# A change to a kernel

A Trainium2 kernel in Tile. Each change is traced through the code before it is run; then its result is given, and at the end why.

## The reference

~~~python
import jax, jax.numpy as jnp
from jax import lax
import numpy as np
D_MODEL = 1024
BATCH = 1
SEQ = 2048
DEPTH = 1
MIX_WIDTH = D_MODEL
HEAD_DIM = 64
ATTN_WIDTH = MIX_WIDTH // 2
ATTN_HEADS = ATTN_WIDTH // HEAD_DIM
SGU_WIDTH = MIX_WIDTH - ATTN_WIDTH
SGU_GROUP_DIM = 64
SGU_GROUPS = SGU_WIDTH // SGU_GROUP_DIM
SGU_CHUNK = 128
DILATED_PATTERNS = ((128, 1), (512, 4), (2048, 16))
BLOCK_Q = 128
ROPE_THETA = 500000.0
ROT_DIM = HEAD_DIM // 4
ROT_HALF = ROT_DIM // 2
D_FF = ((8 * D_MODEL // 3 + 255) // 256) * 256
IN_PROJ_WIDTH = 3 * ATTN_WIDTH + 2 * SGU_WIDTH
RMS_EPS = 1e-6
LN_EPS = 1e-5
kernel_name = "hymba_dilated_attn_gmlp_sandwich_block"
def rms_norm(x, gain):
    xf = x.astype(jnp.float32)
    y = xf * lax.rsqrt(jnp.mean(xf * xf, axis=-1, keepdims=True) + RMS_EPS)
    return (y * gain.astype(jnp.float32)).astype(x.dtype)
def layer_norm(x, gain, bias):
    xf = x.astype(jnp.float32)
    mu = jnp.mean(xf, axis=-1, keepdims=True)
    xc = xf - mu
    y = xc * lax.rsqrt(jnp.mean(xc * xc, axis=-1, keepdims=True) + LN_EPS)
    return (y * gain.astype(jnp.float32) + bias.astype(jnp.float32)).astype(x.dtype)
def partial_rotary(x, positions):
    inv_freq = ROPE_THETA ** (-jnp.arange(0, ROT_DIM, 2, dtype=jnp.float32) / ROT_DIM)
    ang = positions.astype(jnp.float32)[:, :, None, None] * inv_freq
    cos, sin = jnp.cos(ang), jnp.sin(ang)
    xf = x.astype(jnp.float32)
    x1 = xf[..., :ROT_HALF]
    x2 = xf[..., ROT_HALF:ROT_DIM]
    out = jnp.concatenate([x1 * cos - x2 * sin, x2 * cos + x1 * sin, xf[..., ROT_DIM:]], axis=-1)
    return out.astype(x.dtype)
def dilated_window_attention(q, k, v, window, dilation):
    B, H, S, Dh = q.shape
    L = S // dilation
    W = window // dilation
    nblk = -(-L // BLOCK_Q)
    Lp = nblk * BLOCK_Q
    def strided(t):
        return t.reshape(B, H, L, dilation, Dh).transpose(0, 1, 3, 2, 4)
    qs, ks, vs = strided(q), strided(k), strided(v)
    qs = jnp.pad(qs, ((0, 0), (0, 0), (0, 0), (0, Lp - L), (0, 0)))
    kv_pad = ((0, 0), (0, 0), (0, 0), (W, Lp - L), (0, 0))
    kp = jnp.pad(ks, kv_pad)
    vp = jnp.pad(vs, kv_pad)
    blk = jnp.arange(nblk)[:, None]
    col = jnp.arange(BLOCK_Q + W)[None, :]
    idx = blk * BLOCK_Q + col
    kb = kp[:, :, :, idx]
    vb = vp[:, :, :, idx]
    qb = qs.reshape(B, H, dilation, nblk, BLOCK_Q, Dh)
    scale = 1.0 / np.sqrt(HEAD_DIM)
    s = jnp.einsum('bhrnqd,bhrnkd->bhrnqk', qb, kb,
                   preferred_element_type=jnp.float32) * scale
    row = jnp.arange(BLOCK_Q)[:, None]
    dist = row + W - jnp.arange(BLOCK_Q + W)[None, :]
    key_pos = jnp.arange(nblk)[:, None, None] * BLOCK_Q + jnp.arange(BLOCK_Q + W)[None, None, :] - W
    mask = (dist >= 0)[None] & (dist <= W)[None] & (key_pos >= 0)
    s = jnp.where(mask, s, jnp.finfo(jnp.float32).min)
    m = jnp.max(s, axis=-1, keepdims=True)
    p = jnp.exp(s - m)
    denom = jnp.sum(p, axis=-1, keepdims=True)
    o = jnp.einsum('bhrnqk,bhrnkd->bhrnqd', p, vb.astype(jnp.float32)) / denom
    lse = (m + jnp.log(denom))[..., 0]
    o = o.reshape(B, H, dilation, Lp, Dh)[:, :, :, :L]
    lse = lse.reshape(B, H, dilation, Lp)[:, :, :, :L]
    o = o.transpose(0, 1, 3, 2, 4).reshape(B, H, S, Dh)
    lse = lse.transpose(0, 1, 3, 2).reshape(B, H, S)
    return o, lse
def dilated_mixture_attention(q, k, v):
    outs, lses = [], []
    for window, dilation in DILATED_PATTERNS:
        o, lse = dilated_window_attention(q, k, v, window, dilation)
        outs.append(o)
        lses.append(lse)
    wts = jax.nn.softmax(jnp.stack(lses, axis=0), axis=0)
    o = jnp.sum(wts[..., None] * jnp.stack(outs, axis=0), axis=0)
    return o.astype(q.dtype)
def spatial_gating(u, v, ln_gain, ln_bias, w_spatial, b_spatial):
    B, S, _ = u.shape
    u = jax.nn.gelu(u, approximate=False)
    v = layer_norm(jax.nn.gelu(v, approximate=False), ln_gain, ln_bias)
    vc = v.reshape(B, S // SGU_CHUNK, SGU_CHUNK, SGU_GROUPS, SGU_GROUP_DIM)
    causal = jnp.tril(jnp.ones((SGU_CHUNK, SGU_CHUNK), dtype=bool))
    w = jnp.where(causal[None], w_spatial, 0.0).astype(v.dtype)
    mixed = jnp.einsum('gij,bnjgc->bnigc', w, vc) + b_spatial.T[:, :, None].astype(v.dtype)
    return u * mixed.reshape(B, S, SGU_WIDTH)
def setup_inputs(seed: int = 0) -> dict:
    key = jax.random.key(seed)
    ks = jax.random.split(key, 20)
    f32 = jnp.float32
    def nrm(k, shape, scale):
        return jax.random.normal(k, shape, f32) * scale
    def gain(k, width):
        return 1.0 + 0.05 * jax.random.normal(k, (DEPTH, width), f32)
    x = jax.random.normal(ks[0], (BATCH, SEQ, D_MODEL), f32)
    offsets = jax.random.randint(ks[1], (BATCH, 1), 0, 4096, dtype=jnp.int32)
    positions = (jnp.arange(SEQ, dtype=jnp.int32)[None, :] + offsets).astype(jnp.int32)
    return {
        "x": x,
        "positions": positions,
        "pre_mix_norm": gain(ks[2], D_MODEL),
        "w_in": nrm(ks[3], (DEPTH, D_MODEL, IN_PROJ_WIDTH), D_MODEL ** -0.5),
        "sgu_ln_gain": gain(ks[4], SGU_WIDTH),
        "sgu_ln_bias": nrm(ks[5], (DEPTH, SGU_WIDTH), 0.02),
        "sgu_w_spatial": nrm(ks[6], (DEPTH, SGU_GROUPS, SGU_CHUNK, SGU_CHUNK), 0.5 * SGU_CHUNK ** -0.5),
        "sgu_b_spatial": 1.0 + nrm(ks[7], (DEPTH, SGU_GROUPS, SGU_CHUNK), 0.1),
        "attn_out_norm": gain(ks[8], ATTN_WIDTH),
        "sgu_out_norm": gain(ks[9], SGU_WIDTH),
        "w_out": nrm(ks[10], (DEPTH, MIX_WIDTH, D_MODEL), MIX_WIDTH ** -0.5),
        "post_mix_norm": gain(ks[11], D_MODEL),
        "pre_ffn_norm": gain(ks[12], D_MODEL),
        "w_gate": nrm(ks[13], (DEPTH, D_MODEL, D_FF), D_MODEL ** -0.5),
        "w_up": nrm(ks[14], (DEPTH, D_MODEL, D_FF), D_MODEL ** -0.5),
        "w_down": nrm(ks[15], (DEPTH, D_FF, D_MODEL), D_FF ** -0.5),
        "post_ffn_norm": gain(ks[16], D_MODEL),
    }
def reference(x, positions, pre_mix_norm, w_in, sgu_ln_gain, sgu_ln_bias, sgu_w_spatial,
              sgu_b_spatial, attn_out_norm, sgu_out_norm, w_out, post_mix_norm,
              pre_ffn_norm, w_gate, w_up, w_down, post_ffn_norm):
    B, S, _ = x.shape
    for l in range(DEPTH):
        h = rms_norm(x, pre_mix_norm[l])
        proj = h @ w_in[l]
        q, k, v_a, u, v_s = jnp.split(
            proj, [ATTN_WIDTH, 2 * ATTN_WIDTH, 3 * ATTN_WIDTH, 3 * ATTN_WIDTH + SGU_WIDTH], axis=-1)
        q = partial_rotary(q.reshape(B, S, ATTN_HEADS, HEAD_DIM), positions).transpose(0, 2, 1, 3)
        k = partial_rotary(k.reshape(B, S, ATTN_HEADS, HEAD_DIM), positions).transpose(0, 2, 1, 3)
        v_a = v_a.reshape(B, S, ATTN_HEADS, HEAD_DIM).transpose(0, 2, 1, 3)
        attn = dilated_mixture_attention(q, k, v_a)
        attn = attn.transpose(0, 2, 1, 3).reshape(B, S, ATTN_WIDTH)
        sgu = spatial_gating(u, v_s, sgu_ln_gain[l], sgu_ln_bias[l],
                             sgu_w_spatial[l], sgu_b_spatial[l])
        mixed = jnp.concatenate([rms_norm(attn, attn_out_norm[l]),
                                 rms_norm(sgu, sgu_out_norm[l])], axis=-1)
        y = mixed @ w_out[l]
        x = x + rms_norm(y, post_mix_norm[l])
        h = rms_norm(x, pre_ffn_norm[l])
        f = (jax.nn.silu(h @ w_gate[l]) * (h @ w_up[l])) @ w_down[l]
        x = x + rms_norm(f, post_ffn_norm[l])
    return x
_drawn_inputs = setup_inputs
def setup_inputs(seed=0):
    import zlib
    import numpy as np
    out = dict(_drawn_inputs(seed))
    spreads = {}
    factors = {'sgu_ln_gain': 6.077, 'sgu_ln_bias': 32.533}
    for name, (base, spread) in spreads.items():
        noise = np.random.default_rng([zlib.crc32(name.encode()), seed]).standard_normal(out[name].shape)
        drawn = base * np.exp(spread * noise) if base else spread * noise
        out[name] = __import__('jax').numpy.asarray(drawn.astype(out[name].dtype))
    for name, factor in factors.items():
        out[name] = (out[name] * factor).astype(out[name].dtype)
    return out
~~~

## The kernel

This version passes the check below. Parts that the changes do not touch are left out, as marked.

~~~python
from contextlib import ExitStack
from itertools import islice
import numpy as np
import concourse.bass as bass
import concourse.tile as tile
from concourse import mybir
from concourse.masks import make_identity
F32 = mybir.dt.float32
F32R = mybir.dt.float32r
I32 = mybir.dt.int32
AF = mybir.ActivationFunctionType
ALU = mybir.AluOpType
PSUM = bass.MemoryType.PSUM
DRAM = bass.MemoryType.DRAM
P = 128
SEQ = 2048
DM = 1024
NM = 4
TB = 512
NH = 8
HD = 64
DFF = 2816
NFF = DFF // P
KT = DM // P
NEG = -1.0e30
RMS_EPS = 1e-6
LN_EPS = 1e-5
PI = float(np.float32(3.1415925))
def _two_pi_parts(bits, n):
    rest, parts = 2.0 * np.pi, []
    for _ in range(n):
        e = np.floor(np.log2(rest))
        q = 2.0 ** (e - bits + 1)
        part = np.floor(rest / q) * q
        parts.append(float(part))
        rest -= part
    return parts + [float(np.float32(rest))]
def shape_constants():
    i = np.arange(P)
    d = i[None, :] - i[:, None]
    ln2 = 8.0 * np.log(2.0)
    def logmul(dl):
        m = ((dl >= 0) & (dl <= 128)).astype(int) + ((dl >= 0) & (dl % 4 == 0)).astype(int)
        return np.where(m == 0, NEG, np.where(m == 1, 0.0, ln2))
    m0, m1, m2 = (logmul(d + 128 * k) for k in range(3))
    q = np.arange(256)
    r, nq, ii = q // 64, (q // 32) % 2, q % 32
    dt = nq[None, :] * 128 + 4 * ii[None, :] + r[None, :] - i[:, None]
    p1 = np.where((dt >= 0) & (dt <= 128), 0.0, NEG)
    tril = (i[None, :] <= i[:, None]).astype(np.float64)
    freq = np.float32(500000.0) ** (-np.arange(0, 16, 2, dtype=np.float32) / np.float32(16))
    fcol = np.repeat(freq, 16)[:, None]
    return np.ascontiguousarray(
        np.concatenate([m2, m2, m1, m2, m0, m0, m1, p1, tril, fcol], axis=1).astype(np.float32))
W_RAW = 4
HP_W = 1000
HP_E = 1000
HP_Q = 200
HP_O = 100
HP_P = -20
LATE_TAIL = 4
WARM = 24
W_KEPT = 4
SU_AT = 1
XR = 2
PV_LAG = 1
GATE_LAG = 1
PV_BUF = 3
R1 = 1.2
R2 = 1.1
W_SPL = 4
C_S4A = 0
C_S4B = 512
C_P1 = 896
C_TRIL = 1152
C_FREQ = 1280
C_W = 1281
class Body:
    def __init__(self, tc, ctx, t):
        self.tc, self.nc, self.ctx, self.t = tc, tc.nc, ctx, t
        self.const = ctx.enter_context(tc.tile_pool(name="const", bufs=1))
        self.dram = ctx.enter_context(tc.tile_pool(name="scr", bufs=1, space=DRAM))
        self.psd = ctx.enter_context(tc.tile_pool(name="psd", bufs=4, space=PSUM))
        self.psq = ctx.enter_context(tc.tile_pool(name="psq", bufs=2, space=PSUM))
        self.psv = ctx.enter_context(tc.tile_pool(name="psv", bufs=2, space=PSUM))
        self.wp = ctx.enter_context(tc.tile_pool(name="wp", bufs=1))
        self.tiny = ctx.enter_context(tc.tile_pool(name="tiny", bufs=1))
        d = self.dram
        self.kT = [[d.tile([512, TB], F32, name=f"kT{m}_{s}") for s in range(2)] for m in range(NM)]
        self.qT = [[d.tile([512, TB], F32, name=f"qT{m}_{s}") for s in range(2)] for m in range(NM)]
        self.vD = [d.tile([NH, TB, P], F32, name=f"vD{m}") for m in range(NM)]
        self.wc = [[[d.tile([P, 512], F32, name=f"wc{c}_{k}_{s}") for s in range(2)] for k in range(KT)]
                   for c in range(5)]
        self.seen = [False] * 5
        self.h = [None] * NM
        self.su = {}
        self.r0 = [None] * NM
        self.r1 = [None] * NM
        self.fD = [d.tile([NFF, P, TB], F32, name=f"fD{m}") for m in range(NM)]
        self.aT = [d.tile([4, P, TB], F32, name=f"aT{m}") for m in range(NM)]
        self.sT = [d.tile([4, P, TB], F32, name=f"sT{m}") for m in range(NM)]
        self.x1 = [d.tile([TB, DM], F32, name=f"x1_{m}") for m in range(NM)]
        self.rA = [d.tile([2 * TB], F32, name=f"rA{x}") for x in range(2)]
    def dma(self, out, in_):
        if out.dtype == F32R:
            out = out.bitcast(F32)
        if in_.dtype == F32R:
            in_ = in_.bitcast(F32)
        self.nc.sync.dma_start(out, in_)
    def rstd(self, ss, n, inv_n, eps, name, parts=P):
        v = self.nc.vector
        a = self.tiny.tile([parts, n], F32, name=name + "_a", tag="rs_a", bufs=3, padded_shape=[P, 32])
        y = self.tiny.tile([parts, n], F32, name=name + "_y", tag="rs_y", bufs=6, padded_shape=[P, 32])
        w = self.tiny.tile([parts, n], F32, name=name + "_w", tag="rs_w", bufs=3, padded_shape=[P, 32])
        v.tensor_scalar(a, ss, inv_n, eps, ALU.mult, ALU.add)
        v.tensor_scalar(y.bitcast(I32), a.bitcast(I32), 1, None, ALU.logical_shift_right)
        v.tensor_scalar(y.bitcast(I32), y.bitcast(I32), -1, 0x5F3759DF, ALU.mult, ALU.add)
        for _ in range(3):
            v.scalar_tensor_tensor(w, y, -0.5, y, ALU.mult, ALU.mult)
            v.tensor_tensor(w, w, a, ALU.mult)
            v.scalar_tensor_tensor(y, w, 1.5, y, ALU.add, ALU.mult)
        return y
    def wtile(self, src, perm=False, shape=None, save=None, pool=None, bufs=None):
        nc = self.nc
        pool, bufs = (pool, bufs) if pool else (self.wp, W_SPL)
        raw = self.wp.tile([P, 512], F32, name="w_raw", tag="w_raw", bufs=W_RAW)
        hi = pool.tile([P, 512], F32R, name="w_hi", tag="w_hi", bufs=bufs)
        lo = pool.tile([P, 512], F32R, name="w_lo", tag="w_lo", bufs=bufs)
        dst = raw if shape is None else raw.rearrange("p (a b) -> p a b", a=shape)
        self.dma(dst, src)
        if perm:
            rv = raw.rearrange("p (h a d) -> p a h d", h=8, a=8)
            hv = hi.rearrange("p (a h d) -> p a h d", h=8, a=8)
            lv = lo.rearrange("p (a h d) -> p a h d", h=8, a=8)
        else:
            rv, hv, lv = raw, hi, lo
        with self.tc.high_priority(HP_W):
            nc.scalar.copy(hv, rv)
            nc.vector.tensor_tensor(lv, rv, hv.bitcast(F32), ALU.subtract)
        if save is not None:
            self.dma(save[0], hi)
            self.dma(save[1], lo)
        return hi, lo
    def wcached(self, saved):
        nc = self.nc
        hi = self.wp.tile([P, 512], F32R, name="w_hi", tag="w_hi", bufs=W_SPL)
        lo = self.wp.tile([P, 512], F32R, name="w_lo", tag="w_lo", bufs=W_SPL)
        self.dma(hi, saved[0])
        self.dma(lo, saved[1])
        return hi, lo
    def group(self, nk, load, mms, evac, tail=2):
        nc = self.nc
        banks = [self.psd.tile([P, 512], F32, name="d", tag="d") for _ in range(4)]
        def emit(k, w, b):
            ops = mms(k, w, b)
            for j, (lhsT, rhs) in enumerate(ops):
                nc.tensor.matmul(banks[b], lhsT, rhs, start=(k == 0 and j == 0),
                                 stop=(k == nk - 1 and j == len(ops) - 1))
        for k in range(nk - tail):
            w = load(k)
            for b in range(4):
                emit(k, w, b)
            yield
        ws = [load(k) for k in range(nk - tail, nk)]
        for b in range(4):
            for k in range(nk - tail, nk):
                emit(k, ws[k - nk + tail], b)
            with self.tc.high_priority(HP_E):
                evac(b, banks[b])
            yield
    def setup(self, pool):
        nc = self.nc
        c = self.const
        self.ident = c.tile([P, P], F32, name="ident")
        make_identity(nc, self.ident)
        self.su_pool = pool
    def setup_gains(self):
        nc, t, c, pool = self.nc, self.t, self.const, self.su_pool
        self.gT = c.tile([P, 40], F32, name="gT")
        gl = pool.tile([40, P], F32, name="gl")
        for off, name, n in ((0, "pre_mix_norm", 8), (8, "attn_out_norm", 4), (12, "sgu_out_norm", 4),
                             (16, "pre_ffn_norm", 8)):
            self.dma(gl[off:off + n], t[name].rearrange("o (k p) -> (o k) p", p=P))
        self.dma(gl[24:32], t["sgu_b_spatial"][0])
        ps = self.psq.tile([P, 512], F32, name="qk", tag="qk")
        nc.tensor.transpose(ps[:, 0:32], gl[0:32], self.ident[0:32, 0:32])
        nc.scalar.copy(self.gT[:, 0:32], ps[:, 0:32])
    def consts(self, pool):
        self.cst = self.const.tile([P, C_TRIL], F32, name="cst")
        self.cs0 = pool.tile([P, C_W - C_TRIL], F32, name="cs0")
        self.dma(self.cs0, self.t["consts"][:, C_TRIL:C_W])
    def trig(self, pool):
        nc, t, v = self.nc, self.t, self.nc.vector
        pi = pool.tile([P, P], I32, name="pos_i")
        for i in range(8):
            self.dma(pi[16 * i:16 * i + 16], t["positions"].rearrange("o (g t) -> (o g) t", t=P))
        a = pool.tile([P, P], F32, name="ang")
        k = pool.tile([P, P], F32, name="ang_k")
        v.tensor_copy(a, pi)
        v.tensor_scalar(a, a, self.cs0[:, C_FREQ - C_TRIL:C_FREQ - C_TRIL + 1], None, ALU.mult)
        magic = 12582912.0
        for scale, nparts in ((2048.0, 4), (1.0, 3)):
            v.tensor_scalar(k, a, float(1.0 / (2 * np.pi * scale)), magic, ALU.mult, ALU.add)
            v.tensor_scalar(k, k, -magic, None, ALU.add)
            for part in _two_pi_parts(7, nparts):
                v.scalar_tensor_tensor(a, k, -part * scale, a, ALU.mult, ALU.add)
        v.tensor_scalar(a, a, PI, -PI, ALU.min, ALU.max)
        nc.scalar.activation(k, a, AF.Abs)
        v.tensor_scalar(k, k, -1.0, float(np.pi / 2), ALU.mult, ALU.add)
        s = pool.tile([P, P], F32, name="sin_t")
        c = pool.tile([P, P], F32, name="cos_t")
        nc.scalar.activation(s, a, AF.Sin)
        nc.scalar.activation(c, k, AF.Sin)
        self.cosD = self.dram.tile([8, SEQ], F32, name="cosD")
        self.sinD = self.dram.tile([8, SEQ], F32, name="sinD")
        for src, dst in ((s, self.sinD), (c, self.cosD)):
            self.dma(dst.rearrange("i (g t) -> (i g) t", t=P), src)
    def spatial(self, pool):
        nc = self.nc
        w = pool.tile([P, 8, P], F32, name="wsp")
        self.dma(w, self.t["sgu_w_spatial"][0].rearrange("g i j -> i g j"))
        tril = self.cs0[:, 0:P]
        nc.vector.tensor_tensor(w, w, tril.unsqueeze(1).broadcast_to([P, 8, P]), ALU.mult)
        wsh = pool.tile([P, 8, P], F32R, name="wsh")
        wsl = pool.tile([P, 8, P], F32R, name="wsl")
        for half in range(2):
            ps = self.psq.tile([P, 512], F32, name="qk", tag="qk")
            for g in range(4):
                nc.tensor.transpose(ps[:, g * P:(g + 1) * P], w[:, 4 * half + g, :], self.ident)
            h = wsh[:, 4 * half:4 * half + 4, :].rearrange("p g i -> p (g i)")
            lo = wsl[:, 4 * half:4 * half + 4, :].rearrange("p g i -> p (g i)")
            nc.scalar.copy(h, ps)
            nc.vector.tensor_tensor(lo, ps, h.bitcast(F32), ALU.subtract)
        self.wsD = self.dram.tile([P, 2, 8, P], F32, name="wsD")
        self.dma(self.wsD[:, 0], wsh)
        self.dma(self.wsD[:, 1], wsl)
    def prep(self, src, pool, tag, gcol, hi, lo, r=None, first=False):
        nc = self.nc
        def load(n):
            xs[n] = pool.tile([P, 4, 512], F32, name="xs", tag=tag[0], bufs=tag[1])
            for j in range(4):
                self.dma(xs[n][:, j, :], src[j * P:(j + 1) * P, 512 * n:512 * n + 512])
                yield
        xs = [None, None]
        if r is None:
            ss = self.tiny.tile([P, 2, 4], F32, name="ss", tag="ss", bufs=4)
            if first:
                drain(load(0), load(1))
                self.setup_gains()
            for n in range(2):
# ... lines 251 to 254 left out
            if first:
                ps = self.psq.tile([P, 512], F32, name="qk", tag="qk")
# ... lines 257 to 260 left out
        for n in range(2):
# ... lines 262 to 265 left out
            for kt in range(4 * n, 4 * n + 4):
                ps = self.psq.tile([P, 512], F32, name="qk", tag="qk")
# ... lines 268 to 274 left out
    def stats(self, m, pool):
        nc = self.nc
        ss = self.tiny.tile([P, 2, 4], F32, name="ss", tag="ss", bufs=4)
        for n in range(2):
            for j in range(4):
                xr = pool.tile([P, 512], F32, name="xst", tag="xst", bufs=2)
                self.dma(xr, self.t["x"][0, m * TB + j * P:m * TB + (j + 1) * P, 512 * n:512 * n + 512])
                nc.scalar.activation(self.junk, xr, AF.Square, accum_out=ss[:, n, j:j + 1])
                yield
        nc.vector.tensor_tensor(ss[:, 0, :], ss[:, 0, :], ss[:, 1, :], ALU.add)
        r = self.rstd(ss[:, 0, :], 4, 1.0 / DM, RMS_EPS, "nr")
        self.r0[m] = self.tiny.tile([P, 4], F32, name="r0", tag="r0", bufs=2)
        nc.vector.tensor_copy(self.r0[m], r)
    def ip_load(self, c):
        first, self.seen[c] = not self.seen[c], True
        if not first:
            return lambda k: self.wcached(self.wc[c][k])
        w_in = self.t["w_in"][0].rearrange("(k p) c -> k p c", p=P)
        return lambda k: self.wtile(w_in[k, :, c * 512:(c + 1) * 512], save=self.wc[c][k])
    def ip_load2(self, c, pool):
        self.seen[c] = True
        w_in = self.t["w_in"][0].rearrange("(k p) c -> k p c", p=P)
        kept = {}
        def load(k):
            pb = (pool, W_KEPT) if k >= W_SPL else (None, None)
            kept[k] = self.wtile(w_in[k, :, c * 512:(c + 1) * 512], perm=c < 2, pool=pb[0], bufs=pb[1])
            return kept[k]
        def again(k):
            for i in range(2):
                self.dma(self.wc[c][k][i], kept[k][i])
            return kept.pop(k)
        return load, again
    def ip_tiles(self, m, pool):
        self.h[m] = [[pool.tile([P, TB], F32R, name=n, tag=n, bufs=KT) for _ in range(KT)] for n in ("hh", "hl")]
        return self.h[m]
    def ip_start(self, m, pool, first=False):
        hh, hl = self.ip_tiles(m, pool)
        yield from self.prep(self.t["x"][0, m * TB:(m + 1) * TB], self.ip, ("big", 4), 0, hh, hl, self.r0[m], first)
    def tok(self, m):
        hh, hl = self.h[m]
        def mms(k, w, b):
            s = slice(b * P, (b + 1) * P)
            return ((hh[k][:, s], w[0]), (hh[k][:, s], w[1]), (hl[k][:, s], w[0]))
        return mms
    def feat(self, m):
        hh, hl = self.h[m]
        def mms(k, w, b):
            s = slice(b * P, (b + 1) * P)
            return ((w[0][:, s], hh[k]), (w[0][:, s], hl[k]), (w[1][:, s], hh[k]))
        return mms
    def rotary(self, m, pool, tabs, n=1):
        rows = slice(m * TB, (m + 1) * TB)
        cs = pool.tile([P, TB], F32, name="cs", tag="cs", bufs=n)
        sn = pool.tile([P, TB], F32, name="sn", tag="sn", bufs=n)
        for half in range(2):
            for dst, src in ((cs, self.cosD), (sn, self.sinD)):
                self.dma(dst[64 * half:64 * half + 64], src[:, rows].unsqueeze(0).broadcast_to([8, 8, TB]))
        tabs[m] = cs, sn
    def ip_kq(self, m, sec, load, tabs):
        nc, pool, v = self.nc, self.ip, self.nc.vector
        scr = (self.qT, self.kT)[sec][m]
        def evac(b, ps):
            cs, sn = tabs[m]
            oh = pool.tile([P, TB], F32R, name="io", tag="io", bufs=4)
            ol = pool.tile([P, TB], F32R, name="io", tag="io", bufs=4)
            if sec == 0:
                ohv, olv, src = self.s4(oh), self.s4(ol), self.i4(ps)
            else:
                ohv, olv, src = oh, ol, ps
            if b == 0:
                u = pool.tile([P, TB], F32, name="rot", tag="io", bufs=4)
                w = pool.tile([P, TB], F32, name="rot", tag="io", bufs=4)
                v.scalar_tensor_tensor(u[0:64], ps[64:128], -1.0, sn[64:128], ALU.mult, ALU.mult)
                v.tensor_tensor(u[64:128], ps[0:64], sn[0:64], ALU.mult)
                v.tensor_tensor(w, ps, cs, ALU.mult)
                v.tensor_tensor(w, w, u, ALU.add)
                src = self.i4(w) if sec == 0 else w
            nc.scalar.copy(ohv, src)
            v.tensor_tensor(olv, src, ohv.bitcast(F32), ALU.subtract)
            self.dma(scr[0][b * P:(b + 1) * P, :], oh)
            self.dma(scr[1][b * P:(b + 1) * P, :], ol)
        yield from self.group(KT, load, self.feat(m), evac)
    def ip_v(self, m, load):
        nc, pool, v = self.nc, self.ip, self.nc.vector
        def evac(b, ps):
            pv = ps.rearrange("p (h e d) -> p h e d", h=4, e=2)
            for e in range(2):
                vo = pool.tile([P, 4, 2, HD], F32R, name="io", tag="io", bufs=4)
                nc.scalar.copy(vo[:, :, e, :], pv[:, :, e, :])
                v.tensor_tensor(vo[:, :, 1 - e, :], pv[:, :, e, :], vo[:, :, e, :].bitcast(F32), ALU.subtract)
                self.dma(self.vD[m][e::2, b * P:(b + 1) * P, :].rearrange("h p d -> p h d"),
                         vo.rearrange("p h s d -> p h (s d)"))
        yield from self.group(KT, load, self.tok(m), evac)
    def ip_qkv(self, m):
        tabs = {}
        self.rotary(m, self.ip, tabs)
        yield from self.ip_kq(m, 1, self.ip_load(1), tabs)
        yield from self.ip_kq(m, 0, self.ip_load(0), tabs)
        yield from self.ip_v(m, self.ip_load(2))
    def ip_s(self, m, load, big=None):
        nc, pool, v = self.nc, self.ip, self.nc.vector
        big, bufs = big or (pool, 4)
        lng = pool.tile([P, 512], F32, name="lng", tag="cs", bufs=1)
        lnb = pool.tile([P, 512], F32, name="lnb", tag="sn", bufs=1)
        self.dma(lng, self.t["sgu_ln_gain"][0].partition_broadcast(P))
        self.dma(lnb, self.t["sgu_ln_bias"][0].partition_broadcast(P))
        part = self.su[m] = {}
        vs = [None] * 4
        st = self.tiny.tile([P, 4, 3], F32, name="st", tag="st", bufs=2)
        def evac(b, ps):
            vs[b] = pool.tile([P, 512], F32, name="vs", tag="io", bufs=4)
            nc.scalar.activation(vs[b], ps, AF.Gelu, accum_out=st[:, b, 0:1])
            v.tensor_scalar(st[:, b, 1:2], st[:, b, 0:1], -1.0 / 512, None, ALU.mult)
            nc.scalar.activation(self.junk, vs[b], AF.Square, bias=st[:, b, 1:2], accum_out=st[:, b, 2:3])
            if b < 3:
                return
            r = self.rstd(st[:, :, 2], 4, 1.0 / 512, LN_EPS, "ln")
            vh, vl = (big.tile([P, 4, 512], F32R, name=n, tag="big", bufs=bufs) for n in ("vh", "vl"))
            part["vh"], part["vl"] = vh, vl
            for j in range(4):
                v.scalar_tensor_tensor(vs[j], vs[j], st[:, j, 1:2], lng, ALU.add, ALU.mult)
                v.scalar_tensor_tensor(vs[j], vs[j], r[:, j:j + 1], lnb, ALU.mult, ALU.add)
                nc.scalar.copy(vh[:, j, :], vs[j])
                v.tensor_tensor(vl[:, j, :], vs[j], vh[:, j, :].bitcast(F32), ALU.subtract)
        yield from self.group(KT, load, self.tok(m), evac)
    def ip_u(self, m, load):
        part = self.su[m]
        def evac(b, ps):
            if b == 0:
                part["ug"] = self.ip.tile([P, 4, 512], F32, name="ug", tag="big", bufs=4)
            self.nc.scalar.activation(part["ug"][:, b, :], ps, AF.Gelu)
        yield from self.group(KT, load, self.tok(m), evac)
    def ip_su(self, m):
        yield from self.ip_s(m, self.ip_load(4))
        yield from self.ip_u(m, self.ip_load(3))
    def ip_gate(self, m):
        nc, pool, v = self.nc, self.ip, self.nc.vector
        part = self.su.pop(m)
        vh, vl, ug = part["vh"], part["vl"], part["ug"]
        ws = pool.tile([P, 2, 8, P], F32R, name="ws", tag="big", bufs=4)
        self.dma(ws, self.wsD)
        for _ in range(GATE_LAG):
            yield
        for g2 in range(4):
            ps = self.psq.tile([P, 512], F32, name="qk", tag="qk")
            for gg in range(2):
                g = 2 * g2 + gg
                o = ps[:, gg * 256:(gg + 1) * 256]
                c = slice(g * 64, (g + 1) * 64)
                nc.tensor.matmul(o, ws[:, 0, g, :], vh[:, :, c], start=True, stop=False)
                nc.tensor.matmul(o, ws[:, 0, g, :], vl[:, :, c], start=False, stop=False)
                nc.tensor.matmul(o, ws[:, 1, g, :], vh[:, :, c], start=False, stop=True)
            for gg in range(2):
                g = 2 * g2 + gg
                uv = ug[:, :, g * 64:(g + 1) * 64]
                v.scalar_tensor_tensor(uv, ps[:, gg * 256:(gg + 1) * 256].rearrange("p (n c) -> p n c", n=4),
                                       self.gT[:, 24 + g:25 + g], uv, ALU.add, ALU.mult)
            yield
        ss = self.tiny.tile([P, 4], F32, name="ssg", tag="ssg", bufs=2)
        for j in range(4):
            nc.scalar.activation(self.junk, ug[:, j, :], AF.Square, accum_out=ss[:, j:j + 1])
        r = self.rstd(ss, 4, 1.0 / 512, RMS_EPS, "sg")
        for j in range(4):
            nc.scalar.activation(ug[:, j, :], ug[:, j, :], AF.Copy, scale=r[:, j:j + 1])
        for _ in range(GATE_LAG):
            yield
        for ft in range(4):
            ps = self.psq.tile([P, 512], F32, name="qk", tag="qk")
            for j in range(4):
                nc.tensor.transpose(ps[:, j * P:(j + 1) * P], ug[:, j, ft * P:(ft + 1) * P], self.ident)
            o = pool.tile([P, TB], F32, name="io", tag="io", bufs=4)
            nc.scalar.activation(o, ps, AF.Copy, scale=self.gT[:, 12 + ft:13 + ft])
            self.dma(self.sT[m][ft], o)
            yield
    @staticmethod
    def s4(ap):
        return ap.rearrange("p (r i) -> p i r", r=4)
    @staticmethod
    def i4(ap):
        return ap.rearrange("p (i r) -> p i r", r=4)
    def attn_pools(self, pool):
        self.ap = pool
    def stacks(self, x, h):
        nc, pool = self.nc, self.ap
        nkm = 2 * (x + 1)
        def rows(scr):
            return scr.rearrange("(a h d) t -> h a d t", a=8, h=8)[h]
        qs = pool.tile([P, 4, 2, P], F32R, name="qs", tag="qs", bufs=1)
        ql = pool.tile([64, 4, 2, P], F32R, name="ql", tag="ql", bufs=1)
        ks = [pool.tile([P, TB], F32R, name="ks", tag="ks", bufs=4) for _ in range(nkm)]
# ... lines 465 to 472 left out
    def values(self, x, h):
        pool = self.ap
        nkm = 2 * (x + 1)
        v4 = [pool.tile([P, 4, P], F32R, name="v4", tag="v4", bufs=4) for _ in range(nkm)]
        n0 = 0 if x == 0 else 7
        v1t = pool.tile([P, 8 * (x + 1) - n0, P], F32R, name="v1", tag="v1", bufs=1, padded_shape=[P, 9, P])
# ... lines 479 to 487 left out
    def lanes(self, acc, op, name):
        nc, v = self.nc, self.nc.vector
        red = self.tiny.tile([P, 32], F32, name=name + "_r", tag="ln_r", bufs=2)
        oth = self.tiny.tile([P, 32], F32, name=name + "_o", tag="ln_o", bufs=2)
        tr = self.ap.tile([P, 1024], F32, name=name + "_t", tag="mt", bufs=1)
        v.transpose(tr, acc)
        v.tensor_reduce(red, tr.rearrange("p (b j) -> p b j", j=32), mybir.AxisListType.X, op)
        for n in (64, 32):
            v.tensor_copy(oth[0:n], red[n:2 * n])
            v.tensor_tensor(red[0:n], red[0:n], oth[0:n], op)
        return red
    def to_row(self, src, dst, name):
        t = self.tiny.tile([32, 32], F32, name=name + "_w", tag="ln_w", bufs=2)
        self.nc.vector.transpose(t, src)
        self.dma(dst.rearrange("(b a) -> b a", a=32), t)
    @staticmethod
    def qview(u, a):
        if u[1][0] == "s":
            o = u[1][1] * 256 + u[1][2] * 128
            return a[:, o:o + u[2]]
        return a.rearrange("p (r c) -> p r c", r=4)[:, :, 32 * u[1][1]:32 * u[1][2]]
    @staticmethod
    def uview(u, a, off):
        s = a[:, off:off + u[2]]
        return s if u[1][0] == "s" else s.rearrange("p (r c) -> p r c", r=4)
    @staticmethod
    def twins(us):
        return len(us) == 2 and us[0][2] == us[1][2] == 256
# ... lines 516 to 529 left out
    def scores(self, x, h, st):
# ... lines 531 to 537 left out
        def keys4(r, m):
            return lambda lo, hi: ks[m][lo:hi, r::4]
        def keys1(n):
            return lambda lo, hi: ks[n // 4][lo:hi, (n % 4) * P:(n % 4) * P + P]
# ... lines 542 to 563 left out
        def wide(us, u):
            return len(us) == 2 and us[0][2] == 256 and u[2] == 128
        macc = pool.tile([P, 1024], F32, name="macc", tag="acc", bufs=2)
        S = []
        seen = set()
        for us, cm in tiles:
            ps = self.psq.tile([P, 512], F32, name="qk", tag="qk")
# ... lines 571 to 588 left out
            s = pool.tile([P, 512], F32, name="S", tag="S", bufs=self.sbufs)
# ... lines 590 to 609 left out
    def mix(self, x, h, st, pair):
# ... lines 611 to 613 left out
        mb = pool.tile([P, 1024], F32, name="mb", tag="mt", bufs=1)
# ... lines 615 to 618 left out
        dacc = pool.tile([P, 1024], F32, name="dacc", tag="acc", bufs=2)
        yield
        A, B = (slice(0, 64), slice(64, 128)) if h % 2 == 0 else (slice(64, 128), slice(0, 64))
        a1 = pool.tile([P, 1024], F32, name="a1", tag="a1", bufs=1)
        if h % 2 == 0:
            pair["at"] = pool.tile([P, 1024], F32, name="at", tag="at", bufs=1)
            pair["un"] = pool.tile([P, 1024], F32, name="un2", tag="un2", bufs=1)
            pair["rb"] = pool.tile([P, 1024], F32, name="rb", tag="rb", bufs=1)
# ... lines 627 to 629 left out
        for phase in range(2):
            sel = [(us, s) for (us, cm), s in zip(tiles, S) if (cm is None) == (phase == 1)]
            banks = [self.psv.tile([P, 512], F32, name="pv", tag="pv") for _ in range(2)]
# ... lines 633 to 669 left out
            for us, s in sel:
# ... lines 671 to 679 left out
                ph = pool.tile([P, 512], F32R, name="ph", tag="ph", bufs=PV_BUF)
                pl = pool.tile([P, 512], F32R, name="pl", tag="pl", bufs=PV_BUF)
# ... lines 682 to 710 left out
        dd = self.dram.tile([1024], F32, name=f"dd{x}_{h}")
# ... lines 712 to 726 left out
    def attn_norm(self, x):
        red = self.lanes(self.ssq[x], ALU.add, "an")
        r = self.rstd(red[0:32], 32, 1.0 / 512, RMS_EPS, "an", parts=32)
        self.to_row(r, self.rA[x], "an")
        yield
    def ff_pools(self, pool, fpool):
        self.fp = pool
        self.fpool = fpool
    def out_rows(self, m, n_k, load, ops, res, gain, dst, keep, late=False):
        nc, v, pool = self.nc, self.nc.vector, self.fp
        y = [pool.tile([P, 4, 512], F32, name="y", tag="y", bufs=2) for _ in range(2)]
        ss = self.tiny.tile([P, 2, 4], F32, name="ssy", tag="ssy", bufs=3)
        grow = []
        for n in range(2):
            g = pool.tile([P, 512], F32, name="grow", tag="grow", bufs=1)
            self.dma(g, self.t[gain][0, 512 * n:512 * n + 512].partition_broadcast(P))
            grow.append(g)
        if keep:
            sk = self.tiny.tile([P, 2, 4], F32, name="ssk", tag="ssk", bufs=3)
        xs = {}
        todo = [(n, j) for j in range(4) for n in range(2)] if late else [(n, j) for n in range(2) for j in range(4)]
        def fetch(i):
            if i < 8:
                n, j = todo[i]
                tag, bufs = ("ah", KT) if late else ("xr", XR)
                xs[i] = pool.tile([P, 512], F32, name="xr", tag=tag, bufs=bufs)
                self.dma(xs[i], res[j * P:(j + 1) * P, 512 * n:512 * n + 512])
        def row(i, r):
            n, j = todo[i]
            yj = y[n][:, j, :]
            v.scalar_tensor_tensor(yj, yj, r, xs[i], ALU.mult, ALU.add)
            self.dma(dst[j * P:(j + 1) * P, 512 * n:512 * n + 512], yj)
            if keep:
                nc.scalar.activation(self.junk, yj, AF.Square, accum_out=sk[:, n, j:j + 1])
            if not late:
                fetch(i + XR)
        if late:
            for i in range(8):
                fetch(i)
        for n in range(2):
            def evac(b, ps, n=n):
                nc.scalar.activation(self.junk, ps, AF.Square, accum_out=ss[:, n, b:b + 1])
                v.tensor_tensor(y[n][:, b, :], ps, grow[n], ALU.mult)
                if late and n == 1:
                    v.tensor_tensor(ss[:, 0, b:b + 1], ss[:, 0, b:b + 1], ss[:, 1, b:b + 1], ALU.add)
                    r = self.rstd(ss[:, 0, b:b + 1], 1, 1.0 / DM, RMS_EPS, "po")
                    row(2 * b, r)
                    row(2 * b + 1, r)
            yield from self.group(n_k, lambda k, n=n: load(k, n), ops, evac, tail=LATE_TAIL if late and n == 1 else 2)
        if not late:
            for i in range(XR):
                fetch(i)
            v.tensor_tensor(ss[:, 0, :], ss[:, 0, :], ss[:, 1, :], ALU.add)
            r = self.rstd(ss[:, 0, :], 4, 1.0 / DM, RMS_EPS, "po")
            for i, (n, j) in enumerate(todo):
                row(i, r[:, j:j + 1])
        if keep:
            v.tensor_tensor(sk[:, 0, :], sk[:, 0, :], sk[:, 1, :], ALU.add)
            r1 = self.rstd(sk[:, 0, :], 4, 1.0 / DM, RMS_EPS, "pk")
            self.r1[m] = self.tiny.tile([P, 4], F32, name="r1", tag="r1", bufs=NM)
            v.tensor_copy(self.r1[m], r1)
        yield
    def ffn_mid(self, m, nxt):
        if nxt is None:
            yield from self.ffn_down(m)
        else:
            yield from _merge(self.ffn_down(m), 49, self.ffn_prep(nxt), 12)
    def out_proj(self, m):
        nc, t, v, pool = self.nc, self.t, self.nc.vector, self.fp
        ah = [pool.tile([P, TB], F32R, name="ah", tag="ah", bufs=KT) for _ in range(KT)]
        al = [pool.tile([P, TB], F32R, name="al", tag="al", bufs=KT) for _ in range(KT)]
        rb = pool.tile([P, TB], F32, name="rbw", tag="tmp", bufs=4)
        order = [4, 5, 6, 7, 0, 1, 2, 3]
        with self.tc.high_priority(HP_O):
            for kt in order:
                raw = pool.tile([P, TB], F32, name="araw", tag="tmp", bufs=4)
                if kt < 4:
                    if kt == 0:
                        self.dma(rb, self.rA[m // 2][(m % 2) * TB:(m % 2 + 1) * TB].partition_broadcast(P))
                    self.dma(raw, self.aT[m][kt])
                    v.tensor_tensor(raw, raw, rb, ALU.mult)
                    g = self.gT[:, 8 + kt:9 + kt]
                    nc.scalar.activation(ah[kt], raw, AF.Copy, scale=g)
                    v.scalar_tensor_tensor(al[kt], raw, g, ah[kt].bitcast(F32), ALU.mult, ALU.subtract)
                else:
                    self.dma(raw, self.sT[m][kt - 4])
                    nc.scalar.copy(ah[kt], raw)
                    v.tensor_tensor(al[kt], raw, ah[kt].bitcast(F32), ALU.subtract)
        w_out = t["w_out"][0].rearrange("(k p) c -> k p c", p=P)
        def ops(k, w, b):
            s = slice(b * P, (b + 1) * P)
            k = order[k]
            return ((ah[k][:, s], w[0]), (ah[k][:, s], w[1]), (al[k][:, s], w[0]))
        rows = slice(m * TB, (m + 1) * TB)
        yield from self.out_rows(m, KT, lambda k, n: self.wtile(w_out[order[k], :, 512 * n:512 * n + 512]), ops,
                                 t["x"][0, rows], "post_mix_norm", self.x1[m], True)
    def ffn_prep(self, m):
        pool = self.fp
        ah = [pool.tile([P, TB], F32R, name="ah", tag="ah", bufs=KT) for _ in range(KT)]
        al = [pool.tile([P, TB], F32R, name="al", tag="al", bufs=KT) for _ in range(KT)]
        self.act = ah, al
        yield from self.prep(self.x1[m], pool, ("xs", 1), 16, ah, al, self.r1[m])
    def ffn_up(self, m):
        nc, t, v, pool = self.nc, self.t, self.nc.vector, self.fp
        ah, al = self.act
        wg = t["w_gate"][0].rearrange("(k p) c -> p k c", p=P)
        wu = t["w_up"][0].rearrange("(k p) c -> p k c", p=P)
        self.f = [None] * NFF, [None] * NFF
        for g in range(NFF // 2):
            cols = slice(256 * g, 256 * g + 256)
            def load(k):
                ks = slice(2 * k, 2 * k + 2)
                return (self.wtile(wg[:, ks, cols], shape=2), self.wtile(wu[:, ks, cols], shape=2))
            def feat(k, w, b):
                wh, wl = w[b // 2]
                out = []
                for kk in range(2):
                    s = slice(256 * kk + 128 * (b % 2), 256 * kk + 128 * (b % 2) + 128)
                    kt = 2 * k + kk
                    out += [(wh[:, s], ah[kt]), (wh[:, s], al[kt]), (wl[:, s], ah[kt])]
                return out
            hold = {}
            def evac(b, ps, g=g, hold=hold):
                if b < 2:
                    s = pool.tile([P, TB], F32, name="sil", tag="tmp", bufs=4)
                    nc.scalar.activation(s, ps, AF.Silu)
                    hold[b] = s
                else:
                    s = hold[b - 2]
                    v.tensor_tensor(s, ps, s, ALU.mult)
                    ff = 2 * g + b % 2
                    if self.fpool is not None:
                        self.fsplit(ff, s, self.fpool, NFF)
                    else:
                        self.dma(self.fD[m][ff], s)
            yield from self.group(KT // 2, load, feat, evac, tail=1)
    def fsplit(self, ff, s, pool, nb):
        fh, fl = self.f
        fh[ff] = pool.tile([P, TB], F32R, name="fh", tag="fh", bufs=nb)
        fl[ff] = pool.tile([P, TB], F32R, name="fl", tag="fl", bufs=nb)
        self.nc.scalar.copy(fh[ff], s)
        self.nc.vector.tensor_tensor(fl[ff], s, fh[ff].bitcast(F32), ALU.subtract)
    def ffn_down(self, m):
        t, pool = self.t, self.fp
        wd = t["w_down"][0].rearrange("(k p) c -> k p c", p=P)
        fh, fl = self.f
        spill = self.fpool is None
        def load_d(k, n):
            if spill:
                s = pool.tile([P, TB], F32, name="araw", tag="tmp", bufs=4)
                self.dma(s, self.fD[m][k])
                self.fsplit(k, s, pool, 2)
            return self.wtile(wd[k, :, 512 * n:512 * n + 512]) + (fh[k], fl[k])
        def ops(k, w, b):
            s = slice(b * P, (b + 1) * P)
            return ((w[2][:, s], w[0]), (w[2][:, s], w[1]), (w[3][:, s], w[0]))
        rows = slice(m * TB, (m + 1) * TB)
        yield from self.out_rows(m, NFF, load_d, ops, self.x1[m], "post_ffn_norm", t["out"][0, rows], False,
                                 m == NM - 1)
def _merge(a, na, b, nb):
    ia = ib = 0
    live = {0: a, 1: b}
    while live:
        if 1 not in live or (0 in live and ia * nb <= ib * na):
            w = 0
        else:
            w = 1
        try:
            next(live[w])
        except StopIteration:
            del live[w]
        if w == 0:
            ia += 1
        else:
            ib += 1
        yield
def drain(*gens):
    for g in gens:
        for _ in g:
            pass
def chain(*gens):
    for g in gens:
        yield from g
def call(f, *a):
    f(*a)
    yield
def merge(a, na, b, nb):
    drain(_merge(a, na, b, nb))
def build(tc, t):
    G = 8 + 2 * GATE_LAG
    with ExitStack() as ctx:
        b = Body(tc, ctx, t)
        b.junk = b.const.tile([P, 512], mybir.dt.bfloat16, name="junk")
        ipx = ExitStack()
        ip = ipx.enter_context(tc.tile_pool(name="ip", bufs=1, side="left"))
        b.ip = ip
        with tc.tile_pool(name="sp", bufs=1, side="right") as sp:
            with tc.tile_pool(name="su", bufs=1) as su:
                b.setup(su)
                drain(b.ip_start(0, sp, True))
                b.consts(sp)
                b.trig(su)
                w = [b.ip_load2(c, sp) for c in range(5)]
                tabs = {}
                g = b.ip_kq(0, 1, w[1][0], tabs)
                for _ in range(SU_AT):
                    next(g)
                p = b.ip_start(1, ip)
                drain(_merge(g, 10 - SU_AT, chain(islice(p, 8), call(b.rotary, 0, sp, tabs, 2), p), 17))
            with tc.tile_pool(name="su2", bufs=1) as su:
                b.spatial(su)
            b.rotary(1, sp, tabs, 2)
            b.dma(b.cst, t["consts"][:, 0:C_TRIL])
            drain(_merge(chain(b.ip_kq(1, 1, w[1][1], tabs), *(b.ip_kq(m, 0, w[0][m], tabs) for m in range(2)),
                               *(b.ip_v(m, w[2][m]) for m in range(2)), b.ip_s(1, w[4][0]),
                               b.ip_s(0, w[4][1], (sp, 2)), b.ip_u(1, w[3][0])), 80,
                         chain(b.stats(2, sp), b.stats(3, sp)), 16))
            merge(b.ip_u(0, w[3][1]), 10, b.ip_gate(1), G)
            g0 = b.ip_gate(0)
            drain(islice(g0, GATE_LAG + 4))
            drain(_merge(b.ip_start(2, ip), 16, g0, GATE_LAG + 4))
        atx = ExitStack()
        at = atx.enter_context(tc.tile_pool(name="at", bufs=1, side="right"))
        b.attn_pools(at)
        b.sbufs = 12
        ssq = at.tile([P, 1024], F32, name="ssq")
        b.ssq = [ssq, ssq]
        def heads(x):
            st, pair = {}, {}
            yield from b.scores(x, 0, st)
            for h in range(NH):
                ahead = b.scores(x, h + 1, st) if h + 1 < NH else iter(())
                for step in b.mix(x, h, st, pair):
                    yield
                    if step:
                        next(ahead, None)
                        yield
                for _ in ahead:
                    yield
            yield from b.attn_norm(x)
        w1 = chain(b.ip_su(2), _merge(b.ip_qkv(2), 30, b.ip_gate(2), 2 * G), b.ip_start(3, ip), b.ip_su(3),
                   _merge(b.ip_qkv(3), 30, b.ip_gate(3), 2 * G))
        merge(w1, 100 + 12 + 2 * G, heads(0), 175 * R1)
        ipx.close()
        ffx = ExitStack()
        ff = ffx.enter_context(tc.tile_pool(name="ff", bufs=1, side="left"))
        b.ff_pools(ff, None)
        merge(chain(b.out_proj(0), b.out_proj(1), b.ffn_prep(0), b.ffn_up(0), b.ffn_mid(0, 1), b.ffn_up(1),
                    b.ffn_mid(1, None)), 294 + 24, heads(1), (8 * 29 + 1) * R2)
        atx.close()
        ff2 = ctx.enter_context(tc.tile_pool(name="ff2", bufs=1, side="right"))
        drain(b.out_proj(2), b.out_proj(3), b.ffn_prep(2))
        b.ff_pools(ff, ff2)
        drain(b.ffn_up(2), b.ffn_mid(2, 3), b.ffn_up(3), b.ffn_mid(3, None))
        ffx.close()
_INS = ["x", "positions", "pre_mix_norm", "w_in", "sgu_ln_gain", "sgu_ln_bias", "sgu_w_spatial", "sgu_b_spatial",
        "attn_out_norm", "sgu_out_norm", "w_out", "post_mix_norm", "pre_ffn_norm", "w_gate", "w_up", "w_down",
        "post_ffn_norm"]
def kernel(**inputs):
    import concourse.bacc as _bacc
    from concourse.bass_utils import run_bass_kernel_spmd as _run
    nc = _bacc.Bacc("TRN2", target_bir_lowering=False, num_devices=1)
    arrays, args = {}, {}
    for name in _INS:
        a = np.ascontiguousarray(inputs[name])
        arrays[f"in_{name}"] = a
        args[name] = nc.dram_tensor(f"in_{name}", a.shape, mybir.dt.from_np(a.dtype), kind="ExternalInput").ap()
    c = shape_constants()
    arrays["consts"] = c
    args["consts"] = nc.dram_tensor("consts", c.shape, F32, kind="ExternalInput").ap()
    args["out"] = nc.dram_tensor("out", (1, SEQ, DM), F32, kind="ExternalOutput").ap()
    with tile.TileContext(nc) as tc:
        build(tc, args)
    r = _run(nc, [arrays], core_ids=[0])
    return r.results[0]["out"]
~~~

## The check

Each version is built for the chip and then run in the instruction-level simulator with its race detector on. The run must end, and the outputs must be finite and agree with the reference within bounds. A version can fail by a data race, a semaphore race, a deadlock, NaN or inf, wrong values, a read of memory that it has not written, or a refusal by the build. The simulator fills memory that was never written with NaN and refuses most reads of bytes that still belong to an earlier tile. Tile gives a tile its slot at its first write; tiles of one tag take their slots in the order in which the code first writes them, while other ready work may be reordered; a deadlock over slots is found when the kernel is built. The race detector takes semaphore waits and drains, with what follows from them, as order. Queue order serves between TensorE's matmuls and transposes, except in the row-tile case below; on another engine it does not order a compute instruction's write after an earlier compute instruction's read, whatever the distance. It also counts as data races, when nothing orders them, two engines on one PSUM bank and 32-partition quadrant, reads included; two matmuls from different row tiles of one tiling mode into one bank and quadrant; and two Pool instructions in which different Q7 cores both read or both write the same 16 partitions, the cores being counted from each operand's start partition. A wait on an engine's compute instruction covers its earlier compute instructions. Most reads of SBUF or PSUM bytes last written under another tensor's name are refused, padding included.

## Change 1, to the kernel above

~~~diff
--- before.py
+++ after.py
@@ -926,7 +926,7 @@
                 drain(b.ip_start(0, sp, True))
                 b.consts(sp)
                 b.trig(su)
-                w = [b.ip_load2(c, sp) for c in range(5)]
+                w = [b.ip_load2(c, sp) for c in range(2)]
                 tabs = {}
                 g = b.ip_kq(0, 1, w[1][0], tabs)
                 for _ in range(SU_AT):
@@ -938,13 +938,8 @@
             b.rotary(1, sp, tabs, 2)
             b.dma(b.cst, t["consts"][:, 0:C_TRIL])
             drain(_merge(chain(b.ip_kq(1, 1, w[1][1], tabs), *(b.ip_kq(m, 0, w[0][m], tabs) for m in range(2)),
-                               *(b.ip_v(m, w[2][m]) for m in range(2)), b.ip_s(1, w[4][0]),
-                               b.ip_s(0, w[4][1], (sp, 2)), b.ip_u(1, w[3][0])), 80,
+                               b.ip_v(0, b.ip_load(2)), b.ip_su(0)), 60,
                          chain(b.stats(2, sp), b.stats(3, sp)), 16))
-            merge(b.ip_u(0, w[3][1]), 10, b.ip_gate(1), G)
-            g0 = b.ip_gate(0)
-            drain(islice(g0, GATE_LAG + 4))
-            drain(_merge(b.ip_start(2, ip), 16, g0, GATE_LAG + 4))
         atx = ExitStack()
         at = atx.enter_context(tc.tile_pool(name="at", bufs=1, side="right"))
         b.attn_pools(at)
@@ -964,9 +959,12 @@
                 for _ in ahead:
                     yield
             yield from b.attn_norm(x)
-        w1 = chain(b.ip_su(2), _merge(b.ip_qkv(2), 30, b.ip_gate(2), 2 * G), b.ip_start(3, ip), b.ip_su(3),
+        g1 = b.ip_gate(1)
+        w1 = chain(_merge(b.ip_v(1, b.ip_load(2)), 10, b.ip_gate(0), G), b.ip_su(1),
+                   islice(g1, GATE_LAG + 4), _merge(b.ip_start(2, ip), 16, g1, GATE_LAG + 4), b.ip_su(2),
+                   _merge(b.ip_qkv(2), 30, b.ip_gate(2), 2 * G), b.ip_start(3, ip), b.ip_su(3),
                    _merge(b.ip_qkv(3), 30, b.ip_gate(3), 2 * G))
-        merge(w1, 100 + 12 + 2 * G, heads(0), 175 * R1)
+        merge(w1, 130 + 24 + 4 * G, heads(0), 175 * R1)
         ipx.close()
         ffx = ExitStack()
         ff = ffx.enter_context(tc.tile_pool(name="ff", bufs=1, side="left"))
~~~

### Trace

1. The diff, hunk by hunk.
 - Hunk 1: `w` holds `ip_load2` pairs only for c = 0 and 1 (q and k weights), so `kept` tiles in `sp` exist only for those.
 - Hunk 2: before attention, `ip_v(0, b.ip_load(2))` and `ip_su(0)` remain. `ip_v(1)`, `ip_s(1)`, `ip_u(1)`, both gates and `ip_start(2)` leave. Touched: `vD`, `su`, tags "io" and "big", and the `wc` saves.
 - Hunk 3: `w1` now starts with `ip_v(1)` merged with `ip_gate(0)`, then `ip_su(1)`, gate 1 with `ip_start(2)`, then the old list. The merge weight becomes 130 + 24 + 4*G against `heads(0)`.

2. Does dropping c = 2, 3, 4 from `ip_load2` break the weights? `ip_load(2)` in hunk 2 is called as an argument, so `seen[2]` is False and the `wtile(..., save=self.wc[c][k])` form is returned; it saves hi and lo for each k. The second `ip_load(2)`, in `w1`, is evaluated later and returns `wcached`. `ip_su(0)` evaluates `ip_load(4)` and `ip_load(3)` as it runs, saving both; `ip_su(1)` then reads the cached copies, written and tracked earlier in the code. `perm=c < 2` never applied to these sections. The weights close.

3. Does any `w[2]`, `w[3]` or `w[4]` survive? The remaining uses are `w[1][0]`, `w[1][1]` and `w[0][m]`. Each `again` pops what its `load` kept. Nothing indexes past 1.

4. Tag "big" in `ip`, 4 slots. `ip_start(1)` uses it for xs and finishes. `ip_s(0)` takes two (vh, vl), now from `ip` since `big` is None; `ip_u(0)` takes the third and the gate's `ws` the fourth. All four are last used by gate 0, whose merge ends before `ip_su(1)` is emitted. `ip_su(1)` takes three and gate 1's `ws` a fourth. The two xs tiles of `ip_start(2)` are allocated from step 1 of the second merge, after five gate steps: they wait for two of the old vh, vl and ws, whose last matmuls were emitted in those five steps. The first writes come in the order vh, vl, ug, ws, xs, xs, and the mixing steps hold the last use of vh, vl and ws. It closes without a cycle.

5. `hh`/`hl`: h[0] lies in `sp`, and all its readers (`ip_kq(0)`, `ip_v(0)`, `ip_su(0)`) are emitted inside the `with`. h[1] is in `ip`; its last reader is `ip_su(1)`, emitted before `ip_start(2)` writes the same eight slots per tag. `su[0]` lives in `ip`, so gate 0 may run after `sp` closes.

6. The gate iterator: `islice(g1, GATE_LAG + 4)` consumes 5 of 10 yields (1 lag, 4 mixing steps), and the rest, 1 lag plus 4, match the weight given to `_merge`. `ip_gate(1)` is a generator, so `self.su.pop(1)` runs only at its first step, after `ip_su(1)`. `r0[2]` and `r0[3]` come from `stats`, still emitted earlier. These close.

7. What does `heads(0)` read, and is it all written first? kT and qT of blocks 0 and 1 are emitted before the merge. For V, `values` has `nkm = 2 * (x + 1)`, 2 at x = 0, with one `v4` tile per 512-token block, and `v1t` has `8 * (x + 1) - n0` = 8 blocks of 128, or 1024 tokens. So blocks 0 and 1 are both covered. The body of `values` is left out, but these shapes and `self.vD` as the only V store need `vD[1]`.

8. When is `vD[1]` written? Only in `ip_v(1)`'s evac: `self.dma(self.vD[m][e::2, b * P:(b + 1) * P, :]...`. `group` with nk = 8 and tail = 2 yields six times for k = 0..5, then evacuates b = 0..3 at its steps 7, 8, 9 and 10. The inner `_merge(…, 10, gate, 10)` alternates, a first, so these are w1 steps 13, 15, 17 and 19.

9. The outer merge has na = 130 + 24 + 40 = 194 and nb = 210. w1 runs when `ia * nb <= ib * na`. First trip: ia = 0, w1 step 1; then ia = 1 gives 210 > 0, so heads steps. For w1 step 13 (ia = 12): 2520 <= 194*ib needs ib = 13. For step 19 (ia = 18): 3780 needs ib = 20. So 13 steps of `heads(0)` are emitted before any byte of `vD[1]` is written, and 20 before its last 128 rows.

10. How far does `heads(0)` get in 20 steps? It first runs `scores(0, 0)`. The tile list is left out; the work gives an estimate: per residue r, 256 + 128 columns, four residues, 1536 columns or 3 tiles of 512; near-diagonal, 8*256 - 128 = 1920 columns or 4 tiles. That is about 7 tiles. Then `mix(0, 0)` starts near step 8 to 10, and it must have V in SBUF for its first product. The budget agrees: 175 steps over eight heads is about 22 per head, scores and mix together.

11. Could `values` be called late enough? Its call site is not printed. Called from `scores`, it is emitted at about step 1; from `mix`, at about step 8 to 12. All of these precede step 20, and most precede step 13. Even a call after step 13 would meet rows 128 and up unwritten.

12. Could Tile order the read after the later write? Dependencies are taken from the access history in the order the code is written. A read coded before the write is no RAW; the later write becomes a WAR and waits for the read. The read therefore sees `vD[1]` with nothing written in it, on every schedule. Previously both `ip_v(m, w[2][m])` were drained before `heads(0)` was built, which supplied that order.

13. Other new overlap: gate 0 and `scores` share tag "qk" in `psq`, as gate 2 did; the tag's tiles rotate in code order and each is evacuated within its own step. No fault of its own is found.

14. Weighing: weights, slots and generators close. The moved `ip_v(1)` leaves the load of head 0's values ahead of the stores of `vD[1]`. That read is certain in code order and is met when the first head's V is loaded, before any NaN could reach an output. A refusal while building is the lesser possibility. The forecast is a read of never-written memory.

Verdict before the run: it reads memory that it has not written, or goes out of bounds (chance of passing: 4 in 100).

### Result

The version produced NaN or inf.

~~~text
NonfiniteError: vD1_92 has 65536 nan elements, 100%
~~~

## Trying a fix

Steps 7 and 12 found this fault. In `vD1_92`, 65536 elements are one head's 512 by 128 slice of `vD[1]`, all unwritten. `ip_v(1)` must stand before `heads(0)`; only that part of the deferral is the fault, so the other deferred work can stay.

~~~diff
--- before.py
+++ after.py
@@ -939,5 +939,5 @@
             b.dma(b.cst, t["consts"][:, 0:C_TRIL])
             drain(_merge(chain(b.ip_kq(1, 1, w[1][1], tabs), *(b.ip_kq(m, 0, w[0][m], tabs) for m in range(2)),
-                               b.ip_v(0, b.ip_load(2)), b.ip_su(0)), 60,
+                               *(b.ip_v(m, b.ip_load(2)) for m in range(2)), b.ip_su(0)), 70,
                          chain(b.stats(2, sp), b.stats(3, sp)), 16))
         atx = ExitStack()
@@ -961,9 +961,9 @@
             yield from b.attn_norm(x)
         g1 = b.ip_gate(1)
-        w1 = chain(_merge(b.ip_v(1, b.ip_load(2)), 10, b.ip_gate(0), G), b.ip_su(1),
+        w1 = chain(b.ip_gate(0), b.ip_su(1),
                    islice(g1, GATE_LAG + 4), _merge(b.ip_start(2, ip), 16, g1, GATE_LAG + 4), b.ip_su(2),
                    _merge(b.ip_qkv(2), 30, b.ip_gate(2), 2 * G), b.ip_start(3, ip), b.ip_su(3),
                    _merge(b.ip_qkv(3), 30, b.ip_gate(3), 2 * G))
-        merge(w1, 130 + 24 + 4 * G, heads(0), 175 * R1)
+        merge(w1, 120 + 24 + 4 * G, heads(0), 175 * R1)
         ipx.close()
         ffx = ExitStack()
~~~

All stores of `vD[0]` and `vD[1]` are now coded before `heads(0)`, so its reads wait for them. The two `ip_load(2)` calls run in order: the first saves, the second takes the cache after those saves. Gate 0 still ends before `ip_su(1)` takes "big" slots. The remaining risk is a slot cycle or a second early read in a left-out body; the printed lines show neither, so a pass is likely. Chance of passing: 88 in 100.

The patched version passed the check.

The run confirms that coding `ip_v(1)` before `heads(0)` cures the unwritten read; the patched version was not run on a chip. The patch gives up the overlap of that section with `heads(0)` and gate 0; the rest of the deferral stays. Holding `heads(0)` back until `ip_v(1)` has been stepped through inside `w1` would be another place to mend. The new weights 70 and `120 + 24 + 4 * G` were not tested apart from the move.

## Why change 1 failed

The rule comes from how Tile derives order: dependencies follow the access history in code order, so a read coded ahead of its write gets no wait on it. Before the change, `*(b.ip_v(m, w[2][m]) for m in range(2))` stood in a chain that was drained before `heads(0)` was stepped, which put every store of `vD[1]` ahead of its first load.

On a chip (not run) the load would fetch whatever DRAM held; the stores come too late, so values would be wrong.

The trace in hindsight. Steps 8, 9 and 12 decided it, and they hold. The verdict's label is not the one reported: the simulator fills unwritten memory with NaN, and the check reported the unwritten read as that NaN.

Steps 10 and 11 rest on left-out lines: the tile count and the call site of `values` were estimated. The result narrows this a little: all of one head was unwritten, so its load likely preceded the first store. It does not show whether the load is issued in `scores` or in `mix`. Step 14's lesser possibility, a refusal while building, did not occur. The findings of steps 2 to 6 agree with the pass of the patched version, which keeps the weights, gates and generators that they cover, apart from the place of `ip_v(1)`.

To carry over. When a producer moves from a drained stage into a generator merged with its consumer, count merge steps to each load of the consumer and to the last store of the bytes that it reads, because Tile makes a read wait only for writes that are coded before it.
